# tanh(x·w1) times x·w2 through fifteen block products per row triple

A Trainium2 kernel in Tile, and a series of changes to it. Each change is traced through the code, then its result is given.

The kernel splits the 64 row tiles into a head of four, computed by plain f16 matmuls, and 20 triples, each computed by 15 products of summed blocks instead of 18. A Python `Planner` simulates the engines, gives each accumulation chain one of eight PSUM banks and sorts all operations by start time; they are then emitted in that pinned order, and Tile adds the semaphores. Some chains open with a matmul that has `start=True`; others are seeded by a ScalarE or VectorE write and then added to by matmuls with `start` false, so their bank must have its written-bits set in all 512 columns. The set `partial` lists banks where that is not so, and `fitting` keeps seeds out of them. Absolute sums of `x` and the weights end in a flag that starts a general path when the f16 range is unsuitable.

## The reference

~~~python
import numpy as np
def setup_inputs():
    batch, m, k, n = 16, 512, 1024, 768
    return {
        "x": np.random.randn(batch, m, k).astype(np.float32),
        "w1": np.random.randn(k, n).astype(np.float32),
        "w2": np.random.randn(k, n).astype(np.float32),
    }
def reference(x: np.ndarray, w1: np.ndarray, w2: np.ndarray) -> np.ndarray:
    y1 = np.matmul(x, w1)
    y2 = np.matmul(x, w2)
    return (np.tanh(y1) * y2).astype(np.float32)
import numpy as _np_drawn
_drawn = setup_inputs
def setup_inputs():
    _np_drawn.random.seed(238801550)
    return _drawn()
~~~

## The kernel

This version passes the check below.

~~~python
from contextlib import ExitStack
import concourse.bass as bass
import concourse.tile as tile
from concourse import mybir
from concourse._compat import with_exitstack
from concourse.masks import make_identity
ACT = mybir.ActivationFunctionType
ALU = mybir.AluOpType
A_SUMS = (
    (10, 2, 8, "sub"), (3, 1, 2, "add"), (34, 32, 2, "sub"), (35, 34, 1, "sub"), (11, 3, 8, "sub"),
    (51, 16, 35, "add"), (15, 11, 4, "sub"), (31, 16, 15, "sub"), (63, 31, 32, "add"), (21, 10, 31, "add"),
)
B_SUMS = (
    (48, 32, 16, "sub"), (5, 1, 4, "add"), (36, 32, 4, "sub"), (6, 4, 2, "sub"), (37, 1, 36, "sub"),
    (24, 8, 16, "add"), (45, 37, 8, "sub"), (18, 16, 2, "sub"), (29, 5, 24, "sub"), (27, 29, 6, "sub"),
    (26, 2, 24, "sub"),
)
C_OPS = (
    ("p10", "p", (), "c0", 32, 8, True),
    ("p1", "p", (), "c1", 3, 24, True),
    ("p6", "p", (), "c3", 15, 5, True),
    ("p7", "p", (), "c4", 16, 1, True),
    ("copy376", "copy", ("p7",), "s376", "c4", -1),
    ("add312", "add", ("copy376", "p6"), "c5", "c3", "s376", (1, 1)),
    ("p9", "p", ("add312",), "c5", 31, 37, False),
    ("seed56", "seed", ("p9",), "c6", "c5", 1),
    ("p8", "p", ("seed56",), "c6", 21, 36, False),
    ("copy56", "copy", ("p8",), "s56", "c6", -1),
    ("add64", "add", ("copy376", "p10"), "s64", "c0", "s376", (-1, 1)),
    ("t2", "t", ("add64",), 2, "s64", -1),
    ("p14", "p", ("p9", "seed56"), "c5", 63, 32, False),
    ("th2", "th", ("p14",), 2, "c5", 1),
    ("mh2", "mh", ("p14", "th2"), 2, "c5", 1),
    ("p12", "p", ("add64", "p10"), "c0", 35, 26, False),
    ("copy191", "copy", ("p12",), "s191", "c0", -1),
    ("p11", "p", ("copy191", "p12"), "c0", 34, 18, False),
    ("copy63", "copy", ("p11",), "s63", "c0", -1),
    ("p0", "p", ("copy63", "p11"), "c0", 1, 27, False),
    ("t0", "t", ("p0",), 0, "c0", 1),
    ("add2", "add", ("copy63", "p1"), "c2", "c1", "s63", (1, 1)),
    ("m0", "m", ("add2", "t0"), 0, "c2", 1),
    ("add60", "add", ("copy56", "p0"), "c7", "c0", "s56", (1, -1)),
    ("p4", "p", ("add60",), "c7", 10, 45, False),
    ("copy60", "copy", ("p4",), "s60", "c7", -1),
    ("add8", "add", ("copy60", "p6"), "s8", "c3", "s60", (1, 1)),
    ("t1", "t", ("add8",), 1, "s8", 1),
    ("add128", "add", ("copy191", "p1"), "c10", "c1", "s191", (1, 1)),
    ("p13", "p", ("add128",), "c10", 51, 2, False),
    ("m2", "m", ("p13", "t2"), 2, "c10", 1),
    ("p5", "p", ("add128", "add2", "p1"), "c1", 11, 29, False),
    ("add52", "add", ("add128", "add2", "copy60", "p5"), "c1", "c1", "s60", (1, 1)),
    ("seed16", "seed", ("add52",), "c9", "c1", -1),
    ("p2", "p", ("seed16",), "c9", 4, 6, False),
    ("m1", "m", ("p2", "t1"), 1, "c9", 1),
    ("p3", "p", ("add52", "seed16"), "c1", 8, 48, False),
    ("add4", "add", ("copy56", "p3"), "c8", "c1", "s56", (-1, 1)),
    ("th0", "th", ("add4",), 0, "c8", 1),
    ("mh0", "mh", ("add4", "th0"), 0, "c8", 1),
    ("th1", "th", ("p3",), 1, "c1", 1),
    ("mh1", "mh", ("p3", "th1"), 1, "c1", 1),
)
PE_ORDER = "7 0+ 13+ 6 10 4+ 5+ 9 12 1 14 3+ 2+ 11 8"
FIRST_ORDER = "7 10 1 12 6 11 9 14 8"
LAST_ORDER = "0 13 4 5 3 2"
class Planner:
    LATENCY = {"pe": 0.2, "act": 0.14, "dve": 0.13, "pool": 0.2, "sp": 1.6, "cast": 2.2}
    def __init__(self, n_banks):
        self.ops, self.strict, self.chains = {}, [], {}
        self.bank_free = [(0.0, b) for b in range(n_banks)]
        self.partial = set(range(n_banks))
        self.next = {}
    def op(self, name, engines, due, needs, fn, *args, behind=(), issued=(), chains=(), xfer=0.0, latency=None, seeds=False,
           lands=None, hold=0.0):
        assert name not in self.ops, name
        self.ops[name] = dict(engines=engines, due=due, needs=[n for n in needs if n], behind=[n for n in behind if n], issued=[n for n in issued if n], fn=fn, args=args,
                              chains=chains, xfer=xfer, latency=latency, seeds=seeds, lands=lands, hold=hold)
        for c in chains:
            self.chains.setdefault(c, {"left": 0, "bank": None, "end": 0.0})["left"] += 1
    def backward(self, margin):
        users = {n: [] for n in self.ops}
        for n, o in self.ops.items():
            for m in o["needs"]:
                users[m].append(n)
        done, stack = {}, []
        for root in self.ops:
            stack.append((root, False))
            while stack:
                n, ready = stack.pop()
                if n in done:
                    continue
                if not ready:
                    stack.append((n, True))
                    stack.extend((u, False) for u in users[n] if u not in done)
                    continue
                o = self.ops[n]
                due = [1e6 if o["due"] is None else o["due"]]
                if "pe" not in o["engines"]:
                    cost = min(o["engines"].values()) + o["xfer"] + margin.get(n[0], 0.2)
                    due += [done[u] - cost for u in users[n]]
                done[n] = min(due)
        for n, o in self.ops.items():
            o["due"] = done[n]
            for m in o["behind"]:
                users[m].append(n)
            for m in o["issued"]:
                self.next.setdefault(m, []).append(n)
        self.users = users
    def fitting(self, o):
        return [e for e in self.bank_free if not o["seeds"] or e[1] not in self.partial]
    def pick(self, e, options, lag):
        first = min(options)[0]
        s, due, n = min((o for o in options if o[0] <= first + 0.02), key=lambda o: o[1])
        if e in ("pe", "sp"):
            return s, due, n
        until = s + self.ops[n]["engines"][e]
        urgent = [o for o in options if s < o[0] < until and o[1] < due and o[1] + lag < until
                  and due + lag > o[0] + self.ops[o[2]]["engines"][e]]
        return min(urgent, key=lambda o: o[1]) if urgent else (s, due, n)
    def run(self):
        free = {"pe": 0.0, "act": 0.0, "dve": 0.0, "pool": 0.0, "sp": 0.0}
        bandwidth = 1.25
        left = {n: len(o["needs"] + o["behind"] + o["issued"]) for n, o in self.ops.items()}
        ready_at, end, engine_of, start_of = {n: o["hold"] for n, o in self.ops.items()}, {}, {}, {}
        ready = {e: [] for e in free}
        def release(n):
            for e in self.ops[n]["engines"]:
                ready[e].append(n)
        for n in self.ops:
            if not left[n]:
                release(n)
        position, lag = 0, 0.0
        strict = set(self.strict)
        while len(end) < len(self.ops):
            best = None
            for e, names in ready.items():
                options = []
                for n in names:
                    if n in strict and n != self.strict[position]:
                        continue
                    o = self.ops[n]
                    s = max(free[e], ready_at[n])
                    new = [c for c in o["chains"] if self.chains[c]["bank"] is None]
                    if new:
                        fit = self.fitting(o)
                        if not fit:
                            continue
                        s = max(s, min(fit)[0])
                    options.append((s, o["due"], n))
                if not options:
                    continue
                s, due, n = self.pick(e, options, lag)
                if best is None or s < best[0]:
                    best = s, e, n
            assert best, ("stuck", [(n, self.ops[n]["needs"]) for n in self.strict[position:position + 3]])
            s, e, n = best
            o = self.ops[n]
            for c in o["chains"]:
                if self.chains[c]["bank"] is None:
                    entry = min(self.fitting(o))
                    self.bank_free.remove(entry)
                    self.chains[c]["bank"] = entry[1]
                    if not o["seeds"]:
                        (self.partial.add if c[0] in ("T", "f") else self.partial.discard)(entry[1])
            f = s + o["engines"][e]
            free[e] = f
            if o["lands"]:
                done = o["lands"]
                bandwidth = max(bandwidth, done - 1.6)
            elif o["xfer"]:
                bandwidth = max(bandwidth, f) + o["xfer"]
                done = bandwidth + (o["latency"] or self.LATENCY["cast" if e == "pool" else "sp"])
            else:
                done = f
            end[n], engine_of[n], start_of[n] = done, e, s
            for k in o["engines"]:
                ready[k].remove(n)
            if n in strict:
                position += 1
                lag = s - o["due"]
            for c in o["chains"]:
                chain = self.chains[c]
                chain["end"] = max(chain["end"], done + self.LATENCY[e])
                chain["left"] -= 1
                if not chain["left"]:
                    self.bank_free.append((chain["end"], chain["bank"]))
            for u in self.next.get(n, ()):
                ready_at[u] = max(ready_at[u], f)
                left[u] -= 1
                if not left[u]:
                    release(u)
            for u in self.users[n]:
                same = e in ("act", "dve", "pe") and e in self.ops[u]["engines"]
                slack = 1.0 if n in self.ops[u]["behind"] and self.ops[u]["xfer"] else 0.0
                ready_at[u] = max(ready_at[u], done + slack + (0.06 if same else 0.05 if o["xfer"] or o["lands"] else self.LATENCY[e]))
                left[u] -= 1
                if not left[u]:
                    release(u)
        self.end, self.engine_of, self.start_of = end, engine_of, start_of
        return sorted(self.ops, key=lambda n: start_of[n])
def shared_landings(rings, start, latency):
    now, left, place, landed = start, {}, [0] * len(rings), {}
    while any(p < len(r) for p, r in zip(place, rings)):
        active = [j for j, r in enumerate(rings) if place[j] < len(r) and r[place[j]][1] <= now]
        waiting = [r[place[j]][1] for j, r in enumerate(rings) if place[j] < len(r) and r[place[j]][1] > now]
        if not active:
            now = min(waiting)
            continue
        step = min([left.get(j, rings[j][place[j]][2]) * len(active) for j in active] + [t - now for t in waiting])
        now += step
        for j in active:
            left[j] = left.get(j, rings[j][place[j]][2]) - step / len(active)
            if left[j] < 1e-6:
                landed[rings[j][place[j]][0]] = now + latency[j]
                place[j] += 1
                del left[j]
    return landed
@with_exitstack
def kernel_body(
    ctx: ExitStack,
    tc: tile.TileContext,
    x: bass.AP,
    w1: bass.AP,
    w2: bass.AP,
    out: bass.AP,
):
    nc = tc.nc
    P = 128
    B, M, K = x.shape
    _, N = w1.shape
    KO = K // P
    KH = KO // 2
    MT = B * M // P
    F = 512
    G = N - F
    HEAD = 4
    TRIPLES = (MT - HEAD) // 3
    BY_PE = HEAD + 3
    LOW, HIGH = 512.0, 1024.0
    XT_BUFS, S_BUFS, O_BUFS, C_BUFS = 12, 2, 12, 2
    WARM = 18
    AHEAD = 3
    bf16, f16, f32, i32 = mybir.dt.bfloat16, mybir.dt.float16, mybir.dt.float32, mybir.dt.int32
    xf = x.flatten_outer_dims().rearrange("(mt p) k -> mt p k", p=P)
    of = out.flatten_outer_dims().rearrange("(mt p) n -> mt p n", p=P)
    wr = [w.rearrange("(ko ki) n -> ki ko n", ki=P) for w in (w1, w2)]
    fast = ExitStack()
    flags = ctx.enter_context(tc.tile_pool(name="flags", bufs=1))
    bad = flags.tile([P, 1], i32, name="bad")
    once = fast.enter_context(tc.tile_pool(name="once", bufs=1))
    pspool = fast.enter_context(tc.tile_pool(name="ps", bufs=1, space=bass.MemoryType.PSUM))
    banks = [pspool.tile([P, F], f32, name=f"bank{i}") for i in range(8)]
    n_sums = MT + 2 * KO
    sums = once.tile([P, n_sums], f32, name="sums")
    good = once.tile([P, n_sums], f32, name="good")
    count = once.tile([P, 1], bf16, name="count")
    held = once.tile([P, 1], f32, name="held")
    junk = once.tile([P, K], f16, name="junk")
    ones = once.tile([P, P], f32, name="ones")
    ident = once.tile([P, P], f32, name="ident")
    ident_h = once.tile([P, P], f16, name="ident_h")
    wh = once.tile([P, KO, 2 * N], f16, name="wh")
    wsum = {v: once.tile([P, KH, F], f16, name=f"b{v}") for v, *_ in B_SUMS}
    x0 = once.tile([P, K], f32, name="x0")
    S_NAMES = [o[3] for o in C_OPS if o[1] in ("copy", "add") and o[3][0] == "s"]
    arena = once.tile([P, len(S_NAMES) * C_BUFS * F], f32, name="arena")
    SLOTS = len(S_NAMES) * C_BUFS
    c_bufs = {(s, j): arena[:, (n * C_BUFS + j) * F:(n * C_BUFS + j + 1) * F]
              for n, s in enumerate(S_NAMES) for j in range(C_BUFS)}
    s_bufs = {(v, j): once.tile([P, KH, P], f16, name=f"s{v}_{j}") for v, *_ in A_SUMS for j in range(S_BUFS)}
    o_bufs = [once.tile([P, N], f32, name=f"o{j}") for j in range(O_BUFS)]
    xt_bufs = [once.tile([P, KO, P], f16, name=f"xT{j}") for j in range(XT_BUFS)]
    xt_kept = once.tile([P, KO, P], f16, name="xT_kept")
    xh_bufs = [once.tile([P, K], f16, name=f"xh{j}") for j in range(6)]
    def xh_place(mt):
        if mt < BY_PE:
            return mt - 1
        return (mt - BY_PE) % 6
    def xh_before(mt):
        return next((m for m in range(mt - 1, 0, -1) if xh_place(m) == xh_place(mt)), None)
    pin = tc.keep_in_program_order
    engine = {"dve": nc.vector, "act": nc.scalar, "pool": nc.gpsimd, "sp": nc.sync}
    plan = Planner(8)
    op = plan.op
    def bank(chain):
        return banks[plan.chains[chain]["bank"]]
    BLOCK = {"a": 0, "g": F, "b": 2 * F}
    slices = [("a", k) for k in range(KO)] + [(s, k) for s in "gb" for k in (0, 4, 1, 5, 2, 6, 3, 7)]
    def wf(s, k, n=1):
        j = slices.index((s, k)) % SLOTS
        return arena[:, j * F:(j + n) * F]
    def w_cols(s, k):
        return wh[:, k, BLOCK[s]:BLOCK[s] + F]
    def xh(mt):
        return xh_bufs[xh_place(mt)]
    def xt(mt):
        return xt_kept if mt == HEAD - 1 else xt_bufs[mt % XT_BUFS]
    def half(h):
        return slice(h * KH * P, (h + 1) * KH * P)
    def load_x0(e, h):
        pin(nc.sync.dma_start(x0[:, half(h)], xf[0][:, half(h)]))
    def load_w(e, s, k, t=None):
        if s == "g":
            pin(nc.sync.dma_start(wf(s, k, 2).rearrange("p (h t n) -> p h t n", h=2, t=2)[:, :, t, :],
                                  wr[t].rearrange("p (h q) n -> p h q n", h=2)[:, :, k, F:]))
        elif s == "a":
            pin(nc.sync.dma_start(wf(s, k), wr[0][:, k, :F]))
        else:
            pin(nc.gpsimd.dma_start(w_cols(s, k), wr[1][:, k, :F]))
    def load_x(e, mt, h=None):
        cols = slice(0, K) if h is None else half(h)
        pin(nc.gpsimd.dma_start(xh(mt)[:, cols], xf[mt][:, cols]))
    def copy(e, dst, src):
        if e == "act":
            pin(nc.scalar.copy(dst, src))
        else:
            pin(engine[e].tensor_copy(dst, src))
    def cast_w(e, s, k):
        copy(e, w_cols(s, k), wf(s, k))
    def t_bank(mt, chain):
        b = bank(chain)
        return b if mt == 0 else b.bitcast(f16)[:, :F]
    def transpose_pe(e, mt, h, chain):
        src, one = (x0, ident) if mt == 0 else (xh(mt), ident_h)
        for k in range(KH):
            pin(nc.tensor.transpose(t_bank(mt, chain)[:, k * P:(k + 1) * P],
                                    src[:, (h * KH + k) * P:(h * KH + k + 1) * P], one))
    def evacuate(e, mt, h, chain):
        copy(e, xt(mt)[:, h * KH:(h + 1) * KH, :].rearrange("p k m -> p (k m)"), t_bank(mt, chain))
    def transpose(e, mt):
        pin(nc.sync.dma_start_transpose(xt(mt), xh(mt)))
    def abs_sum(e, src, column, scale=1.0):
        pin(nc.scalar.activation(junk[:, :src.shape[-1]], src, ACT.Abs, scale=scale,
                                 accum_out=sums[:, column:column + 1]))
    def abs_x(e, mt):
        abs_sum(e, xh(mt) if mt else x0, mt)
    def abs_w(e, t, k):
        abs_sum(e, wh[:, k, t * N:(t + 1) * N], MT + t * KO + k, K / N)
    def w_block(v, ks):
        if v in wsum:
            return wsum[v][:, ks, :]
        bit = v.bit_length() - 1
        lo = BLOCK["abg"[bit % 3]]
        return wh[:, bit // 3 * KH + ks.start:bit // 3 * KH + ks.stop, lo:lo + F]
    def w_rhs(v, k):
        return w_block(v, slice(k, k + 1))[:, 0, :]
    OP = {"add": ALU.add, "sub": ALU.subtract}
    def w_sum(e, v, a, b, how, ks):
        pin(engine[e].tensor_tensor(w_block(v, ks), w_block(a, ks), w_block(b, ks), OP[how]))
    def x_operand(i, v):
        if v & (v - 1):
            return s_bufs[v, i % S_BUFS]
        bit = v.bit_length() - 1
        return xt(HEAD + 3 * i + bit // 2)[:, bit % 2 * KH:(bit % 2 + 1) * KH, :]
    def x_sum(e, i, v, a, b, how):
        pin(engine[e].tensor_tensor(x_operand(i, v), x_operand(i, a), x_operand(i, b), OP[how]))
    def out_tile(mt):
        return o_bufs[mt % O_BUFS]
    def store(e, mt, lo=0, n=N):
        pin(nc.sync.dma_start(of[mt][:, lo:lo + n], out_tile(mt)[:, lo:lo + n]))
    def mm(e, chain, mt, k, rhs, first):
        pin(nc.tensor.matmul(bank(chain), xt(mt)[:, k, :], rhs, start=first, stop=k == KO - 1, skip_group_check=True))
    def plain_tanh(e, mt, lo, n, chain, at):
        pin(nc.scalar.activation(out_tile(mt)[:, lo:lo + n], bank(chain)[:, at:at + n], ACT.Tanh))
    def plain_mul(e, mt, lo, n, chain, at):
        o = out_tile(mt)[:, lo:lo + n]
        pin(nc.vector.tensor_tensor(o, o, bank(chain)[:, at:at + n], ALU.mult))
    def place(i, name):
        if name[0] == "c":
            return bank((i, name))
        return c_bufs[name, i % C_BUFS]
    def product(e, i, dst, a, b, begins):
        for k in range(KH):
            pin(nc.tensor.matmul(place(i, dst), x_operand(i, a)[:, k, :], w_rhs(b, k),
                                 start=begins and k == 0, stop=k == KH - 1, skip_group_check=True))
    def c_copy(e, i, dst, src, sign):
        pin(nc.scalar.activation(place(i, dst), place(i, src), ACT.Copy, scale=float(sign)))
    def c_add(e, i, dst, src, other, signs):
        a, b = place(i, src), place(i, other)
        if signs == (-1, 1):
            a, b = b, a
        pin(nc.vector.tensor_tensor(place(i, dst), a, b, ALU.add if signs == (1, 1) else ALU.subtract))
    def c_tanh(e, i, r, src, lo, n, sign):
        pin(nc.scalar.activation(out_tile(HEAD + 3 * i + r)[:, lo:lo + n], place(i, src)[:, :n], ACT.Tanh,
                                 scale=float(sign)))
    def c_mul(e, i, r, src, lo, n, at):
        o = out_tile(HEAD + 3 * i + r)[:, lo:lo + n]
        pin(nc.vector.tensor_tensor(o, o, place(i, src)[:, at:at + n], ALU.mult))
    def flag_1(e):
        pin(nc.vector.tensor_scalar(good, sums, HIGH, None, ALU.is_le))
    def flag_2(e):
        pin(nc.vector.scalar_tensor_tensor(good, sums, LOW, good, ALU.is_ge, ALU.mult))
    def flag_3(e):
        with nc.allow_low_precision(reason="whole numbers under 256"):
            pin(nc.vector.tensor_reduce(count, good, mybir.AxisListType.X, ALU.add))
    def flag_4(e):
        pin(nc.tensor.matmul(bank("flag")[:, :8], ones.bitcast(bf16)[:, 1:2 * P:2], count.to_broadcast([P, 8]), start=True, stop=True))
    def flag_5(e):
        pin(nc.vector.tensor_scalar(bad, bank("flag")[:, :1], float(P * n_sums) * 2.0 ** -12, None, ALU.not_equal))
    def gate(e, s, k):
        pin(nc.gpsimd.tensor_copy(held, w_cols(s, k)[:, :1]))
    MM = 0.2158
    SLOT = KH * MM
    CAST = {"a": {"dve": 0.37}, "g": {"act": 0.495}}
    START = 27.6
    ORIGIN = START - 6 * SLOT
    position = {}
    for n, entry in enumerate(PE_ORDER.split()):
        for i in range(TRIPLES):
            position["p" + entry.rstrip("+"), i] = (i + (entry[-1] == "+")) * 15 + n
    for n, p in enumerate(FIRST_ORDER.split()):
        position["p" + p, 0] = 6 + n
    for n, p in enumerate(LAST_ORDER.split()):
        position["p" + p, TRIPLES - 1] = TRIPLES * 15 + n
    sequence = sorted((z, i, p) for (p, i), z in position.items())
    slot_of = {(i, p): ORIGIN + z * SLOT for z, i, p in sequence}
    plan.strict = [f"{p}.{i}" for _, i, p in sequence]
    XW, XX = 0.655, 1.4
    on_sp = ["x00"] + [f"a{k}" for k in range(KO)] + [f"g{k}{t}" for k in range(KH) for t in range(2)]
    on_sp.insert(4, "x01")
    on_pool = [f"x{mt}{h}" for h in range(2) for mt in (1, 2, 3)]
    late = [f"b{k}" for s, k in slices if s == "b"]
    rows_in = (HEAD + 2, HEAD, HEAD + 1)
    GATE = ("g", 0)
    rings = [[(n, 0.75, 0.655) for n in on_sp],
             [(n, 1.5 + 0.6 * j, 0.68) for j, n in enumerate(on_pool)] + [(n, 16.2 + 0.6 * j, 0.68) for j, n in enumerate(late)] +
             [(f"x{mt}", 22.5 + 0.6 * j, XX) for j, mt in enumerate(rows_in)]]
    lands = shared_landings(rings, 0.75, (2.1, 2.6))
    for n, what in enumerate(on_sp):
        before = [f"L{on_sp[n - 1]}"] if n else []
        if what[0] == "x":
            op(f"L{what}", {"sp": 0.05}, 0.1 * n - 100, [], load_x0, int(what[2]), issued=before, lands=lands[what])
        else:
            s, k = what[0], int(what[1])
            j = slices.index((s, k))
            old = [slices[i - SLOTS] for i in range(j, j + 1 + (s == "g")) if i >= SLOTS]
            op(f"L{what}", {"sp": 0.05}, 0.1 * n - 100, [], load_w, s, k, int(what[2]) if s == "g" else None, issued=before,
               behind=[f"c{a}{b}" for a, b in old], lands=lands[what])
    for n, what in enumerate(on_pool):
        op(f"L{what}", {"pool": 0.58}, 0.1 * n - 100, [], load_x, int(what[1]), int(what[2]),
           issued=[f"L{on_pool[n - 1]}"] if n else [], lands=lands[what])
    op("gate", {"pool": 0.1}, 0.0, ["c%s%d" % GATE], gate, *GATE)
    for n, what in enumerate(late):
        op(f"c{what}", {"pool": 0.58}, 0.1 * n, [], load_w, "b", int(what[1]), issued=[f"c{late[n - 1]}" if n else "gate"], lands=lands[what])
    for n, mt in enumerate(rows_in):
        op(f"L{mt}", {"pool": 0.58}, 1 + 0.1 * n, [], load_x, mt, issued=[f"L{rows_in[n - 1]}" if n else f"c{late[-1]}"], lands=lands[f"x{mt}"])
    landed = {}
    for s, k in slices:
        loads = [f"g{k % KH}{t}" for t in range(2)] if s == "g" else [f"{s}{k}"]
        landed[s, k] = max(lands[n] for n in loads)
        if s != "b":
            op(f"c{s}{k}", CAST[s], landed[s, k] + 0.3, [f"L{n}" for n in loads], cast_w, s, k)
    all_casts = [f"c{s}{k}" for s, k in slices if s != "b"]
    for t in range(2):
        for k in range(KO):
            late = START + 32 + 8 * (t * KO + k)
            op(f"aw{t}{k}", {"act": 0.81}, late + 6, [f"cg{k}", f"c{'ab'[t]}{k}"], abs_w, t, k, hold=late)
    def by_pe(mt, h, due, load):
        fp32 = mt == 0
        op(f"PT{mt}{h}", {"pe": 0.44 if fp32 else 0.24}, due, [load], transpose_pe, mt, h, ("T", mt, h), chains=[("T", mt, h)])
        op(f"e{mt}{h}", {"dve": 0.6 if fp32 else 0.45, "act": 0.5} if mt < HEAD else {"act": 0.5}, due + 0.4, [f"PT{mt}{h}"], evacuate, mt, h, ("T", mt, h),
           chains=[("T", mt, h)])
    for mt in range(HEAD):
        for h in range(2):
            by_pe(mt, h, lands[f"x{mt}{h}"] - 2, f"Lx{mt}{h}")
        op(f"D{mt}", {"act": 1.05}, START + 8, [f"Lx{mt}0", f"Lx{mt}1"], abs_x, mt, hold=11 + 4 * mt)
    for mt in rows_in:
        for h in range(2):
            by_pe(mt, h, lands[f"x{mt}"] - 2, f"L{mt}")
    def made(mt):
        return [f"e{mt}0", f"e{mt}1"] if mt < BY_PE else [f"T{mt}"]
    xt_readers = {mt: [] for mt in range(MT)}
    def plain(mt, s, due, behind=()):
        for n, k in enumerate([k for u, k in slices if u == s]):
            before = list(behind) + ([f"m{mt}{s}0"] if n else [])
            op(f"m{mt}{s}{k}", {"pe": MM}, due(n), [f"c{s}{k}", f"e{mt}{k // KH}"], mm, (s, mt), mt, k, w_cols(s, k), n == 0,
               behind=before, chains=[(s, mt)])
        last = [f"m{mt}{s}{k}" for k in range(KO)]
        xt_readers[mt] += last
        return last
    outs = {mt: [] for mt in range(MT)}
    def reuse_out(mt):
        return [f"st{mt - O_BUFS}"] if mt >= O_BUFS else []
    def finals(mt, s, due, last):
        if s != "b":
            lo, n = (0, F) if s == "a" else (F, G)
            op(f"th{s}{mt}", {"act": 0.5 if n == F else 0.28}, due, last, plain_tanh, mt, lo, n, (s, mt), 0,
               behind=reuse_out(mt), chains=[(s, mt)])
        if s != "a":
            lo, n, at = (0, F, 0) if s == "b" else (F, G, G)
            op(f"mu{s}{mt}", {"dve": 0.6 if n == F else 0.33}, due, last + [f"th{'a' if s == 'b' else s}{mt}"], plain_mul, mt, lo, n,
               (s, mt), at, chains=[(s, mt)])
            outs[mt].append(f"mu{s}{mt}")
    for n, s in enumerate("agb"):
        for mt in range(HEAD):
            if (s, mt) == ("g", HEAD - 1):
                due, behind = (lambda n: 1e4 + n), [f"p0.{TRIPLES - 1}"]
            else:
                due, behind = (lambda n: landed[slices["agb".index(s) * KO + n]] + 0.8 + 0.02 * mt), []
            finals(mt, s, due(KO - 1) + (5.0, 3.0, 4.0)[n], plain(mt, s, due, behind))
    c_ops = {o[0]: o for o in C_OPS}
    readers = {}
    for o in C_OPS:
        for operand in ((o[4],) if o[1] in ("t", "m", "th", "mh") else o[4:6] if o[1] == "add" else ()):
            if operand[0] == "s":
                readers.setdefault(operand, []).append(o[0])
    a_readers = {v: [] for v, *_ in A_SUMS}
    for o in C_OPS:
        if o[1] == "p" and o[4] in a_readers:
            a_readers[o[4]].append(o[0])
    for v, a, b, _ in A_SUMS:
        for u in (a, b):
            if u in a_readers:
                a_readers[u].append(f"S{v}")
    pieces = [slice(0, 2), slice(2, 4)]
    def w_needs(v, q):
        if v in wsum:
            return [f"B{v}.{q}"]
        bit = v.bit_length() - 1
        return [f"c{s}{k}" for s in "abg"[bit % 3] for k in range(bit // 3 * KH + pieces[q].start, bit // 3 * KH + pieces[q].stop)]
    for v, a, b, how in B_SUMS:
        for q, ks in enumerate(pieces):
            op(f"B{v}.{q}", {"dve": 0.6}, None, w_needs(a, q) + w_needs(b, q), w_sum, v, a, b, how, ks)
    def x_needs(i, v):
        if v & (v - 1):
            return [f"S{v}.{i}"]
        bit = v.bit_length() - 1
        mt = HEAD + 3 * i + bit // 2
        return [f"e{mt}{bit % 2}"] if mt < BY_PE else [f"T{mt}"]
    LAST = 2.0
    TIME = {"t": 0.5, "m": 0.6, "th": 0.28, "mh": 0.33, "add": 0.6, "copy": 0.5, "seed": 0.5, "p": SLOT}
    soonest, until = {}, {}
    for i in range(TRIPLES):
        for name, kind, needs, *_ in C_OPS:
            soonest[i, name] = max([until[i, n] for n in needs] + ([slot_of[i, name]] if kind == "p" else []))
            until[i, name] = soonest[i, name] + TIME[kind] + 0.2
        for v, a, b, how in A_SUMS:
            op(f"S{v}.{i}", {"dve": 0.335}, None, x_needs(i, a) + x_needs(i, b), x_sum, i, v, a, b, how,
               behind=[f"{r}.{i - S_BUFS}" for r in a_readers[v]] if i >= S_BUFS else [])
            for u in (a, b):
                if not u & (u - 1):
                    xt_readers[HEAD + 3 * i + (u.bit_length() - 1) // 2].append(f"S{v}.{i}")
        for o in C_OPS:
            name, kind, needs = o[:3]
            needs = [f"{n}.{i}" for n in needs]
            chains = sorted({(i, p) for p in o[3:6] if isinstance(p, str) and p[0] == "c"})
            if kind == "p":
                needs += x_needs(i, o[4]) + w_needs(o[5], 0) + w_needs(o[5], 1)
                op(f"{name}.{i}", {"pe": SLOT}, slot_of[i, name], needs, product, i, *o[3:], chains=chains)
                if not o[4] & (o[4] - 1):
                    xt_readers[HEAD + 3 * i + (o[4].bit_length() - 1) // 2].append(f"{name}.{i}")
                continue
            if kind in ("seed", "copy", "add"):
                before = []
                if o[3][0] == "s":
                    before = [f"{r}.{i - C_BUFS}" for r in readers[o[3]]] if i >= C_BUFS else all_casts
                if kind == "add":
                    op(f"{name}.{i}", {"dve": 0.6}, None, needs, c_add, i, *o[3:], behind=before, chains=chains, seeds=True)
                else:
                    op(f"{name}.{i}", {"act": 0.495}, None, needs, c_copy, i, *o[3:], behind=before, chains=chains, seeds=True)
                continue
            r = o[3]
            mt = HEAD + 3 * i + r
            due = soonest[i, name] + LAST
            if kind in ("t", "th"):
                lo, n = (0, F) if kind == "t" else (F, G)
                op(f"{name}.{i}", {"act": 0.5 if n == F else 0.285}, due, needs, c_tanh, i, r, o[4], lo, n, o[5],
                   behind=reuse_out(mt), chains=chains)
            else:
                lo, n, at = (0, F, 0) if kind == "m" else (F, G, G)
                op(f"{name}.{i}", {"dve": 0.6 if n == F else 0.335}, due + 1, needs, c_mul, i, r, o[4], lo, n, at, chains=chains)
                outs[mt].append(f"{name}.{i}")
    for mt in range(MT):
        i = (mt - HEAD) // 3 if mt >= HEAD else -1
        if mt == HEAD - 1:
            op(f"st{mt}", {"sp": 0.05}, 60, ["mub3"], store, mt, 0, F, behind=["p0.2"], xfer=0.7)
            op(f"st{mt}M", {"sp": 0.05}, 2e4, ["mug3"], store, mt, F, G, xfer=0.4)
            continue
        late = [f"p0.{i + 1}"] if i < TRIPLES - 1 else []
        if i < 0:
            late = [f"p{(12, 14, 0, 0)[mt]}.1"]
        op(f"st{mt}", {"sp": 0.05}, slot_of[max(i, 0), "p2"] + 12, outs[mt], store, mt, behind=late, xfer=1.0)
    for mt in range(BY_PE, MT):
        back = xh_before(mt)
        free = [] if back is None else ([f"PT{back}0", f"PT{back}1"] if back < BY_PE else [f"T{back}"]) + [f"D{back}"]
        op(f"L{mt}", {"pool": 0.58}, None, [], load_x, mt,
           issued=[f"L{mt - 1}" if mt > BY_PE else f"L{rows_in[-1]}"] + ([f"T{mt - AHEAD}"] if mt - AHEAD >= BY_PE else []),
           behind=free, xfer=XX)
        op(f"T{mt}", {"sp": 0.05}, None, [f"L{mt}"], transpose, mt, issued=[f"T{mt - 1}"] if mt > BY_PE else [],
           behind=xt_readers[mt - XT_BUFS] if mt >= XT_BUFS and mt - XT_BUFS != HEAD - 1 else [], xfer=1.2, latency=3.0)
    for mt in range(HEAD, MT):
        i, r = divmod(mt - HEAD, 3)
        soon = START + 3 + 1.1 * r if i == 0 else slot_of[i, "p7"] - 8 + 4.3 * r
        op(f"D{mt}", {"act": 1.05}, soon + 4, [f"L{mt}"], abs_x, mt, hold=soon)
    op("f1", {"dve": 0.3}, None, [], flag_1, behind=[f"D{mt}" for mt in range(MT)] + [f"aw{t}{k}" for t in range(2) for k in range(KO)])
    op("f2", {"dve": 0.2}, None, ["f1"], flag_2)
    op("f3", {"dve": 0.2}, None, ["f2"], flag_3)
    op("f4", {"pe": 0.1}, ORIGIN, [], flag_4, behind=["f3"], chains=["flag"])
    op("f5", {"dve": 0.2}, ORIGIN + 15 * SLOT * TRIPLES - 10, ["f4"], flag_5, chains=["flag"])
    plan.backward({"S": 1.5, "T": 4.0, "L": 6.0, "B": 0.5})
    order = plan.run()
    soon = {"L" + n for n in on_pool[:3]} | {"L" + n for n in on_sp[:4]}
    pin(nc.vector.memset(ones, 2.0 ** -12))
    for n in range(WARM):
        pin(nc.tensor.matmul(banks[n % 8][:, n // 8 % 2 * 2 * P:][:, :2 * P], ones.bitcast(bf16)[:, :P], ones.bitcast(bf16), start=True, stop=True))
    for n in sorted(soon, key=lambda n: plan.start_of[n]):
        o = plan.ops[n]
        o["fn"](plan.engine_of[n], *o["args"])
    make_identity(nc, ident)
    pin(nc.vector.tensor_copy(ident_h, ident))
    for n in order:
        if n not in soon:
            o = plan.ops[n]
            o["fn"](plan.engine_of[n], *o["args"])
    fast.close()
    flag = nc.values_load(bad[:1, :1], min_val=0, max_val=1)
    with tc.If(flag > 0, preferred_fallthrough_block=False):
        general_path(tc, xf, wr, of, N, F)
def general_path(tc, xf, wr, of, N, F):
    nc = tc.nc
    P = 128
    MT, _, K = xf.shape
    KO = K // P
    G = N - F
    f16, f32, i32 = mybir.dt.float16, mybir.dt.float32, mybir.dt.int32
    with ExitStack() as stack:
        pool = lambda name, bufs, **k: stack.enter_context(tc.tile_pool(name=name, bufs=bufs, **k))
        once = pool("general", 1)
        work = pool("general_work", 2)
        ps = pool("general_ps", 2, space=bass.MemoryType.PSUM)
        def powers(total, n, tag):
            p = work.tile([P, n], f32, name=tag)
            nc.vector.tensor_scalar(p.bitcast(i32), total.bitcast(i32), 0x7F800000, None, ALU.bitwise_and)
            nc.vector.tensor_scalar(p, p, 2.0 ** -100, 2.0 ** 100, ALU.max, ALU.min)
            r = work.tile([P, n], f32, name=tag + "r")
            nc.vector.reciprocal(r, p)
            return p, r
        ones = once.tile([P, P], f32, name="g_ones")
        nc.vector.memset(ones, 2.0 ** -12)
        asum = once.tile([P, 2, KO], f32, name="g_asum")
        junk = once.tile([P, K], f16, name="g_junk")
        wf = [once.tile([P, KO, N], f32, name=f"g_wf{t}") for t in range(2)]
        wh = [once.tile([P, KO, N], f16, name=f"g_wh{t}") for t in range(2)]
        w_p = once.tile([P, 2], f32, name="g_wp")
        for t in range(2):
            nc.sync.dma_start(wf[t], wr[t])
            for k in range(KO):
                nc.scalar.activation(junk[:, :N], wf[t][:, k, :], ACT.Abs, accum_out=asum[:, t, k:k + 1])
            part = work.tile([P, 1], f32, name="g_part")
            nc.vector.tensor_reduce(part, asum[:, t, :], mybir.AxisListType.X, ALU.add)
            total = ps.tile([P, F], f32, name="g_total")
            nc.tensor.matmul(total[:, :1], ones, part, start=True, stop=True)
            p, r = powers(total[:, :1], 1, "g_w")
            nc.vector.tensor_copy(w_p[:, t:t + 1], p)
            for k in range(KO):
                nc.vector.tensor_scalar(wh[t][:, k, :], wf[t][:, k, :], r, None, ALU.mult)
        with tc.For_i(0, MT, 1) as i:
            xt32 = work.tile([P, K], f32, name="g_x")
            nc.sync.dma_start(xt32, xf[i])
            s = work.tile([P, 1], f32, name="g_s")
            nc.scalar.activation(junk, xt32, ACT.Abs, scale=2.0 ** -12, accum_out=s)
            p, r = powers(s, 1, "g_xp")
            xh = work.tile([P, K], f16, name="g_xh")
            nc.vector.tensor_scalar(xh, xt32, r, None, ALU.mult)
            xt = work.tile([P, KO, P], f16, name="g_xt")
            nc.sync.dma_start_transpose(xt, xh)
            scale = work.tile([P, 2], f32, name="g_scale")
            nc.vector.tensor_scalar(scale, w_p, p, None, ALU.mult)
            o = work.tile([P, N], f32, name="g_o")
            for lo, n in ((0, F), (F, G)):
                y = [ps.tile([P, F], f32, name=f"g_y{t}") for t in range(2)]
                for t in range(2):
                    for k in range(KO):
                        nc.tensor.matmul(y[t][:, :n], xt[:, k, :], wh[t][:, k, lo:lo + n],
                                         start=k == 0, stop=k == KO - 1)
                nc.scalar.activation(o[:, lo:lo + n], y[0][:, :n], ACT.Tanh, scale=scale[:, :1])
                nc.vector.scalar_tensor_tensor(o[:, lo:lo + n], y[1][:, :n], scale[:, 1:2], o[:, lo:lo + n],
                                               ALU.mult, ALU.mult)
            nc.sync.dma_start(of[i], o)
_INS = ['x', 'w1', 'w2']
_OUTS = [((16, 512, 768), 'float32')]
def kernel(**inputs):
    import numpy as _np
    import concourse.bacc as _bacc
    import concourse.tile as _tile
    from concourse import mybir as _mybir
    from concourse.bass_utils import run_bass_kernel_spmd as _run
    nc = _bacc.Bacc("TRN2", target_bir_lowering=False, num_devices=1)
    arrays, args = {}, []
    for name in _INS:
        a = _np.ascontiguousarray(inputs[name])
        if a.dtype.kind in "iu":
            a = a.astype(_np.int64)
        arrays[f"in_{name}_dram"] = a
        args.append(nc.dram_tensor(f"in_{name}_dram", a.shape, _mybir.dt.from_np(a.dtype), kind="ExternalInput").ap())
    for i, (shape, dtype) in enumerate(_OUTS):
        dt = _mybir.dt.from_np(_np.dtype(dtype))
        args.append(nc.dram_tensor(f"out_{i}_dram", shape, dt, kind="ExternalOutput").ap())
    with _tile.TileContext(nc) as tc:
        kernel_body(tc, *args)
    r = _run(nc, [arrays], core_ids=[0])
    got = tuple(r.results[0][f"out_{i}_dram"] for i in range(len(_OUTS)))
    return got[0]
~~~

## The check

Each version is built for the chip and then run in the instruction-level simulator with its race detector on. The run must end, and the outputs must be finite and agree with the reference within bounds. A version can fail by a data race (a PSUM bank conflict among them), a semaphore race, a deadlock, NaN or inf, wrong values, a read of memory that it has not written, or a refusal by the build. The simulator fills memory that was never written with NaN and refuses most reads of bytes that still belong to an earlier tile. Tile gives a tile its slot at its first write; tiles of one tag take their slots in the order in which the code first writes them, while other ready work may be reordered; a deadlock over slots is found when the kernel is built.

## Change 1, to the kernel above

~~~diff
--- before.py
+++ after.py
@@ -60,7 +60,7 @@
     ("mh1", "mh", ("p3", "th1"), 1, "c1", 1),
 )
 PE_ORDER = "7 0+ 13+ 6 10 4+ 5+ 9 12 1 14 3+ 2+ 11 8"
-FIRST_ORDER = "7 10 1 12 6 11 9 14 8"
+FIRST_ORDER = "7 1 10 6 12 9 11 8 14"
 LAST_ORDER = "0 13 4 5 3 2"
 class Planner:
     LATENCY = {"pe": 0.2, "act": 0.14, "dve": 0.13, "pool": 0.2, "sp": 1.6, "cast": 2.2}
@@ -156,7 +156,7 @@
             o = self.ops[n]
             for c in o["chains"]:
                 if self.chains[c]["bank"] is None:
-                    entry = min(self.fitting(o))
+                    entry = min(self.fitting(o), key=lambda b: (b[0] > s, b[1] not in self.partial, b[0]))
                     self.bank_free.remove(entry)
                     self.chains[c]["bank"] = entry[1]
                     if not o["seeds"]:
@@ -235,10 +235,12 @@
     HEAD = 4
     TRIPLES = (MT - HEAD) // 3
     BY_PE = HEAD + 3
+    FP32 = ((0, 0), (1, 0))
     LOW, HIGH = 512.0, 1024.0
-    XT_BUFS, S_BUFS, O_BUFS, C_BUFS = 12, 2, 12, 2
-    WARM = 18
-    AHEAD = 3
+    XT_BUFS, S_BUFS, O_BUFS, C_BUFS = 12, 2, 9, 2
+    WARM = 14
+    AHEAD = 4
+    S_AHEAD = 4.0
     bf16, f16, f32, i32 = mybir.dt.bfloat16, mybir.dt.float16, mybir.dt.float32, mybir.dt.int32
     xf = x.flatten_outer_dims().rearrange("(mt p) k -> mt p k", p=P)
     of = out.flatten_outer_dims().rearrange("(mt p) n -> mt p n", p=P)
~~~

The change reorders `FIRST_ORDER`, makes `Planner.run` prefer already free, `partial` banks, cuts `O_BUFS` to 9 and `WARM` to 14, raises `AHEAD` to 4, and adds two unused constants. Two things are to be checked: whether every seeded chain gets a bank whose written-bits are set in all columns, and whether `th2.2`, waiting on `st3` behind `p0.2`, leaves banks for the strict products between.

`partial` starts with all eight banks, so the 14 warm-up matmuls decide nothing. A bank leaves it only when a non-seed chain that is neither transpose nor flag opens there; `mm` and `product` then write 512 columns from `start=True`. `fitting` still drops partial banks for seeds, and the new key only ranks what `fitting` returns. Since `s` is at least the smallest free time, an entry with `b[0] <= s` exists. Every seed therefore meets bits set in all columns.

With nine output buffers, row 12 is `th2.2` and waits on `st3`, so c5 of triple 2 stays open past `p0.2`. Between `p14.2` and `p0.2` the strict order is `p3.1`, `p2.1`, `p11.2`, `p8.2`, `p7.3`, and only `p7.3` opens a chain. Held until `p0.2` are c0, c1, c2, c3, c5 and c10 of triple 2: six banks. c9, c8 and c1 of triple 1 and c6 of triple 2 close through `m1.1`, `mh0.1`, `mh1.1` and `copy56.2`, none of them behind `p0.2`, so the other two banks keep returning and `p7.3` gets one.

Verdict: it passes the check.

Result: the version passed the check.

## Change 2, to the kernel above

~~~diff
--- before.py
+++ after.py
@@ -160,7 +160,7 @@
                     self.bank_free.remove(entry)
                     self.chains[c]["bank"] = entry[1]
                     if not o["seeds"]:
-                        (self.partial.add if c[0] in ("T", "f") else self.partial.discard)(entry[1])
+                        (self.partial.add if c[0] == "T" else self.partial.discard)(entry[1])
             f = s + o["engines"][e]
             free[e] = f
             if o["lands"]:
~~~

The change stops `Planner.run` from adding the bank used by the `"flag"` chain to `partial`, so that only transpose chains mark their bank there. Two things are to be checked: whether any chain seeded in the bank that `flag_4` used finds written-bits set in every column its products add to, and whether every other non-transpose chain leaves its bank written across all `F` columns.

`flag_4` is one matmul into `bank("flag")[:, :8]` with `start=True`. By the Trainium skill's page on PSUM this clears the written-bits of the whole 2 KiB bank and sets them only where it writes, here 8 of 512 columns; ScalarE and VectorE writes set none. `D63` is held until 0.6 µs after the slot of `p7.19`; `f1` to `f3` follow, and `f4`, due at `ORIGIN`, outranks every product, so it falls early in the last triple. `f5` hands the bank back unmarked. `p6.19` and `p10.19` open c3 and c0 on other banks, and `add312.19` opens c5 on this one.

`p9.19` has `start` false, so in columns 8 to 511 it overwrites the seed instead of adding to it. `seed56`, `copy56`, `add60` and `copy60` carry the loss into `s60`, then into `t1.19` and, through `add52` and `seed16`, into `m1.19`.

Plain groups and `product` do write all 512 columns. The flag group is the one exception, now classed with them, and part of the last triple's output is wrong.

Verdict: it gives wrong values.

Result: the version gave wrong values.

~~~text
output 0 (16, 512, 768): relative error 3.434e-01 (under 2e-2 is asked for); farthest at (15, 317, 373): -226.88104248046875 for 142.85421752929688
~~~

## Change 3, to the kernel above

~~~diff
--- before.py
+++ after.py
@@ -70,10 +70,10 @@
         self.partial = set(range(n_banks))
         self.next = {}
     def op(self, name, engines, due, needs, fn, *args, behind=(), issued=(), chains=(), xfer=0.0, latency=None, seeds=False,
-           lands=None, hold=0.0):
+           lands=None):
         assert name not in self.ops, name
         self.ops[name] = dict(engines=engines, due=due, needs=[n for n in needs if n], behind=[n for n in behind if n], issued=[n for n in issued if n], fn=fn, args=args,
-                              chains=chains, xfer=xfer, latency=latency, seeds=seeds, lands=lands, hold=hold)
+                              chains=chains, xfer=xfer, latency=latency, seeds=seeds, lands=lands)
         for c in chains:
             self.chains.setdefault(c, {"left": 0, "bank": None, "end": 0.0})["left"] += 1
     def backward(self, margin):
@@ -120,7 +120,7 @@
         free = {"pe": 0.0, "act": 0.0, "dve": 0.0, "pool": 0.0, "sp": 0.0}
         bandwidth = 1.25
         left = {n: len(o["needs"] + o["behind"] + o["issued"]) for n, o in self.ops.items()}
-        ready_at, end, engine_of, start_of = {n: o["hold"] for n, o in self.ops.items()}, {}, {}, {}
+        ready_at, end, engine_of, start_of = dict.fromkeys(self.ops, 0.0), {}, {}, {}
         ready = {e: [] for e in free}
         def release(n):
             for e in self.ops[n]["engines"]:
@@ -160,7 +160,7 @@
                     self.bank_free.remove(entry)
                     self.chains[c]["bank"] = entry[1]
                     if not o["seeds"]:
-                        (self.partial.add if c[0] in ("T", "f") else self.partial.discard)(entry[1])
+                        (self.partial.add if c[0] == "T" else self.partial.discard)(entry[1])
             f = s + o["engines"][e]
             free[e] = f
             if o["lands"]:
@@ -274,7 +274,9 @@
     def xh_place(mt):
         if mt < BY_PE:
             return mt - 1
-        return (mt - BY_PE) % 6
+        if mt < 15:
+            return (mt - BY_PE) % 3
+        return (3, 2, 0, 1)[(mt - 15) % 4]
     def xh_before(mt):
         return next((m for m in range(mt - 1, 0, -1) if xh_place(m) == xh_place(mt)), None)
     pin = tc.keep_in_program_order
@@ -452,8 +454,7 @@
     all_casts = [f"c{s}{k}" for s, k in slices if s != "b"]
     for t in range(2):
         for k in range(KO):
-            late = START + 32 + 8 * (t * KO + k)
-            op(f"aw{t}{k}", {"act": 0.81}, late + 6, [f"cg{k}", f"c{'ab'[t]}{k}"], abs_w, t, k, hold=late)
+            op(f"aw{t}{k}", {"act": 0.81}, START + 26 + 8 * (t * KO + k), [f"cg{k}", f"c{'ab'[t]}{k}"], abs_w, t, k)
     def by_pe(mt, h, due, load):
         fp32 = mt == 0
         op(f"PT{mt}{h}", {"pe": 0.44 if fp32 else 0.24}, due, [load], transpose_pe, mt, h, ("T", mt, h), chains=[("T", mt, h)])
@@ -462,7 +463,7 @@
     for mt in range(HEAD):
         for h in range(2):
             by_pe(mt, h, lands[f"x{mt}{h}"] - 2, f"Lx{mt}{h}")
-        op(f"D{mt}", {"act": 1.05}, START + 8, [f"Lx{mt}0", f"Lx{mt}1"], abs_x, mt, hold=11 + 4 * mt)
+        op(f"D{mt}", {"act": 1.05}, START + 20 + 2 * mt, [f"Lx{mt}0", f"Lx{mt}1"], abs_x, mt)
     for mt in rows_in:
         for h in range(2):
             by_pe(mt, h, lands[f"x{mt}"] - 2, f"L{mt}")
@@ -588,9 +589,7 @@
         op(f"T{mt}", {"sp": 0.05}, None, [f"L{mt}"], transpose, mt, issued=[f"T{mt - 1}"] if mt > BY_PE else [],
            behind=xt_readers[mt - XT_BUFS] if mt >= XT_BUFS and mt - XT_BUFS != HEAD - 1 else [], xfer=1.2, latency=3.0)
     for mt in range(HEAD, MT):
-        i, r = divmod(mt - HEAD, 3)
-        soon = START + 3 + 1.1 * r if i == 0 else slot_of[i, "p7"] - 8 + 4.3 * r
-        op(f"D{mt}", {"act": 1.05}, soon + 4, [f"L{mt}"], abs_x, mt, hold=soon)
+        op(f"D{mt}", {"act": 1.05}, START - 9 + 4.33 * (mt - HEAD) if mt >= BY_PE + 3 else START + 8 + 1.5 * (mt - BY_PE) if mt >= BY_PE else START + 14 + 2 * mt, [f"L{mt}"], abs_x, mt)
     op("f1", {"dve": 0.3}, None, [], flag_1, behind=[f"D{mt}" for mt in range(MT)] + [f"aw{t}{k}" for t in range(2) for k in range(KO)])
     op("f2", {"dve": 0.2}, None, ["f1"], flag_2)
     op("f3", {"dve": 0.2}, None, ["f2"], flag_3)
~~~

The change removes `hold` from the planner, gives the absolute-sum operations new due times, rotates rows from `BY_PE` on through three, then four `xh_bufs`, and stops marking the `"flag"` bank `partial`. Two things are to be checked: whether each load into a reused `xh_bufs` entry follows its last row's transpose and `abs_x`, and whether seeds placed after `flag_4` find full written-bits in their bank.

`xh_before` searches back for the last row of the same `xh_place`: row 7 finds row 1, row 10 finds 7, row 15 finds 4, row 16 finds 12, row 19 finds 15. Each `L{mt}` stands behind that row's `T` (or both its `PT`) and its `D`, so no buffer is refilled under a reader.

`flag_4` writes `[:, :8]` with `start=True`; by the Trainium skill's page on PSUM the other 504 columns of the bank keep cleared bits. Without `hold`, `D63` needs only `L63`, which is issued after `T60`, and that waits for the readers of row 48 in triple 14. So `f1` to `f4` fall well before the last triple, among the products of triples 16 and 17, and `f5` returns the bank with `discard` done.

Up to eight chains are open at once, so the bank is soon reopened: `seed16.16` opens c9 on it. `p2.16` has `start` false and overwrites the seed in columns 8 to 511. `m1.16` then multiplies by `p2` alone, and that block of the output is wrong.

Verdict: it gives wrong values.

Result: the version gave wrong values.

~~~text
output 0 (16, 512, 768): relative error 1.016e-01 (under 2e-2 is asked for); farthest at (13, 232, 128): -70.59603881835938 for 71.29731750488281
~~~

## Change 4, to the kernel above

~~~diff
--- before.py
+++ after.py
@@ -588,9 +588,7 @@
         op(f"T{mt}", {"sp": 0.05}, None, [f"L{mt}"], transpose, mt, issued=[f"T{mt - 1}"] if mt > BY_PE else [],
            behind=xt_readers[mt - XT_BUFS] if mt >= XT_BUFS and mt - XT_BUFS != HEAD - 1 else [], xfer=1.2, latency=3.0)
     for mt in range(HEAD, MT):
-        i, r = divmod(mt - HEAD, 3)
-        soon = START + 3 + 1.1 * r if i == 0 else slot_of[i, "p7"] - 8 + 4.3 * r
-        op(f"D{mt}", {"act": 1.05}, soon + 4, [f"L{mt}"], abs_x, mt, hold=soon)
+        op(f"D{mt}", {"act": 1.05}, START - 9 + 4.33 * (mt - HEAD) if mt >= BY_PE + 3 else START + 8 + 1.5 * (mt - BY_PE) if mt >= BY_PE else START + 14 + 2 * mt, [f"L{mt}"], abs_x, mt)
     op("f1", {"dve": 0.3}, None, [], flag_1, behind=[f"D{mt}" for mt in range(MT)] + [f"aw{t}{k}" for t in range(2) for k in range(KO)])
     op("f2", {"dve": 0.2}, None, ["f1"], flag_2)
     op("f3", {"dve": 0.2}, None, ["f2"], flag_3)
~~~

The change drops the `hold` on the `abs_x` operations of rows from `HEAD` on and gives them due times from a formula in `mt`. Two things are to be checked: whether `flag_1` still follows every write into `sums`, and whether the bank of the `"flag"` chain, wherever `flag_4` now falls, is kept from seeded chains until a full-width group has rewritten it.

`sums` has `MT + 2 * KO` = 80 columns: `abs_x` writes 64, `abs_w` 16. `f1` lists all 64 `D` and all 16 `aw` operations in `behind`. `run` releases an operation only when `left`, which counts `needs`, `behind` and `issued`, reaches zero, and sets its `ready_at` past the ends of those in `needs` and `behind`. Sorted by start time, `flag_1` is emitted after all 80 writers, and Tile makes VectorE wait for ScalarE. Due times move the `D` operations but remove no edge.

`f4` can now fall before the last triple. It sets 8 of 512 columns and, by the Trainium skill's page on PSUM, clears the bits of the rest. The chain key `"flag"` begins with `"f"`, so `partial.add` marks the bank and `fitting` refuses it to seeds. Only a non-seed opening such as c0, c1, c3 or c4 unmarks it, and its first matmul writes 512 columns with `start=True`. Seven clean banks hold c0, c1, c3, c5, c6 of one triple and c1, c9 of the last; c10 can wait until `mh2` closes c5. Seeds always meet full bits.

Verdict: it passes the check.

Result: the version passed the check.

## Change 5, on top of change 4

~~~diff
--- before.py
+++ after.py
@@ -70,10 +70,10 @@
         self.partial = set(range(n_banks))
         self.next = {}
     def op(self, name, engines, due, needs, fn, *args, behind=(), issued=(), chains=(), xfer=0.0, latency=None, seeds=False,
-           lands=None, hold=0.0):
+           lands=None):
         assert name not in self.ops, name
         self.ops[name] = dict(engines=engines, due=due, needs=[n for n in needs if n], behind=[n for n in behind if n], issued=[n for n in issued if n], fn=fn, args=args,
-                              chains=chains, xfer=xfer, latency=latency, seeds=seeds, lands=lands, hold=hold)
+                              chains=chains, xfer=xfer, latency=latency, seeds=seeds, lands=lands)
         for c in chains:
             self.chains.setdefault(c, {"left": 0, "bank": None, "end": 0.0})["left"] += 1
     def backward(self, margin):
@@ -120,7 +120,7 @@
         free = {"pe": 0.0, "act": 0.0, "dve": 0.0, "pool": 0.0, "sp": 0.0}
         bandwidth = 1.25
         left = {n: len(o["needs"] + o["behind"] + o["issued"]) for n, o in self.ops.items()}
-        ready_at, end, engine_of, start_of = {n: o["hold"] for n, o in self.ops.items()}, {}, {}, {}
+        ready_at, end, engine_of, start_of = dict.fromkeys(self.ops, 0.0), {}, {}, {}
         ready = {e: [] for e in free}
         def release(n):
             for e in self.ops[n]["engines"]:
@@ -274,7 +274,9 @@
     def xh_place(mt):
         if mt < BY_PE:
             return mt - 1
-        return (mt - BY_PE) % 6
+        if mt < 15:
+            return (mt - BY_PE) % 3
+        return (3, 2, 0, 1)[(mt - 15) % 4]
     def xh_before(mt):
         return next((m for m in range(mt - 1, 0, -1) if xh_place(m) == xh_place(mt)), None)
     pin = tc.keep_in_program_order
@@ -452,8 +454,7 @@
     all_casts = [f"c{s}{k}" for s, k in slices if s != "b"]
     for t in range(2):
         for k in range(KO):
-            late = START + 32 + 8 * (t * KO + k)
-            op(f"aw{t}{k}", {"act": 0.81}, late + 6, [f"cg{k}", f"c{'ab'[t]}{k}"], abs_w, t, k, hold=late)
+            op(f"aw{t}{k}", {"act": 0.81}, START + 26 + 8 * (t * KO + k), [f"cg{k}", f"c{'ab'[t]}{k}"], abs_w, t, k)
     def by_pe(mt, h, due, load):
         fp32 = mt == 0
         op(f"PT{mt}{h}", {"pe": 0.44 if fp32 else 0.24}, due, [load], transpose_pe, mt, h, ("T", mt, h), chains=[("T", mt, h)])
@@ -462,7 +463,7 @@
     for mt in range(HEAD):
         for h in range(2):
             by_pe(mt, h, lands[f"x{mt}{h}"] - 2, f"Lx{mt}{h}")
-        op(f"D{mt}", {"act": 1.05}, START + 8, [f"Lx{mt}0", f"Lx{mt}1"], abs_x, mt, hold=11 + 4 * mt)
+        op(f"D{mt}", {"act": 1.05}, START + 20 + 2 * mt, [f"Lx{mt}0", f"Lx{mt}1"], abs_x, mt)
     for mt in rows_in:
         for h in range(2):
             by_pe(mt, h, lands[f"x{mt}"] - 2, f"L{mt}")
~~~

The change removes `hold` from the planner, gives the remaining absolute-sum operations new due times, and rotates rows from `BY_PE` on through three, then four `xh_bufs`. Two things are to be checked: whether each load under the new `xh_place`, also across row 15, follows the transpose and `abs_x` of the buffer's last row, and whether seeds placed after `flag_4` avoid its partly written bank.

Rows 7 to 14 take places 0, 1, 2 in turn; rows from 15 on take 3, 2, 0, 1. `xh_before` derives the last row of a place from `xh_place` itself: row 7 finds row 1, row 10 finds 7, and across the switch row 15 finds row 4, 16 finds 12, 17 finds 13, 18 finds 14, 19 finds 15. `L{mt}` stands behind that row's `T`, or for rows below `BY_PE` both its `PT`, and behind its `D`. Those are all readers of the buffer, so each refill is emitted after them. No remaining call passes `hold`, which only delayed a start and carried no dependency.

`f4` follows `D63` and the 16 `aw` operations wherever these now fall. Its matmul covers columns 0 to 7 with `start=True`, leaving 504 columns with cleared bits. The printed test `c[0] in ("T", "f")` puts that bank into `partial` when `f4` opens the chain, and `fitting` filters it out for every seed. It leaves the set when a `p` chain opens there, whose first matmul rewrites 512 columns, so later seeds are added to and not overwritten.

Verdict: it passes the check.

Result: the version passed the check.

## Change 6, to the kernel above

~~~diff
--- before.py
+++ after.py
@@ -479,7 +479,7 @@
         return last
     outs = {mt: [] for mt in range(MT)}
     def reuse_out(mt):
-        return [f"st{mt - O_BUFS}"] if mt >= O_BUFS else []
+        return [f"st{mt - O_BUFS}"] if mt >= HEAD + O_BUFS else []
     def finals(mt, s, due, last):
         if s != "b":
             lo, n = (0, F) if s == "a" else (F, G)
@@ -489,7 +489,7 @@
             lo, n, at = (0, F, 0) if s == "b" else (F, G, G)
             op(f"mu{s}{mt}", {"dve": 0.6 if n == F else 0.33}, due, last + [f"th{'a' if s == 'b' else s}{mt}"], plain_mul, mt, lo, n,
                (s, mt), at, chains=[(s, mt)])
-            outs[mt].append(f"mu{s}{mt}")
+            outs[mt].insert(0 if s == "b" else 1, f"mu{s}{mt}")
     for n, s in enumerate("agb"):
         for mt in range(HEAD):
             if (s, mt) == ("g", HEAD - 1):
~~~

The change makes `reuse_out` return no store for rows 12 to 15 and inserts the plain multiplies into `outs` in a set order. Two things are to be checked: whether `st0` to `st3` are emitted before the first tanh of rows 12 to 15 writes the same `o_bufs`, and whether each `st{mt}` of rows 0 to 2 still needs both multiplies.

Rows 12 to 15 use `o_bufs[0]` to `o_bufs[3]`. `st0` is behind `p12.1`, `position` 23; row 12's first tanh, `t2.2`, needs `add64.2` and so `p10.2`, position 34, eleven products later. Rows 13 and 14 begin with `t0.3` and `t1.3`, after `p0.3`, while `st1` and `st2` are behind `p14.1` and `p0.1`. The closest pair is row 15: `st3` is behind `p0.2`, position 46, and is ready 1.0 + 0.2 µs after it ends. `t2.3` needs `p10.3`, position 49, which ends three products or 2.59 µs after `p0.2`, and then 0.2 + 0.6 + 0.13 µs for `add64.3`. An SP operation takes 0.05 µs and `st3` is due at 60, so all four stores are emitted first, and Tile makes each tanh wait for the store's read.

In `finals`, `s` runs through `"agb"`: `mug{mt}` is inserted into an empty list, then `mub{mt}` at index 0. Rows 0 to 2 hold both names, and `left` counts both, so each store still follows two multiplies. Only their order in the list differs.

Verdict: it passes the check.

Result: the version passed the check.
